# A change to a kernel

A Trainium2 kernel in raw Bass. Each change is traced through the code before it is run; then its result is given, and at the end why.

## The inputs

From the reference program:

~~~python
D_MODEL = 1024
BATCH = 1
SEQ = 512
DEPTH = 2
RMS_EPS = 1e-6
LN_EPS = 1e-5
MIX_WIDTH = D_MODEL
POOL_WIDTH = MIX_WIDTH // 2
POOL_WINDOWS = (2, 4, 8, 16)
POOL_GROUPS = len(POOL_WINDOWS)
POOL_GROUP_DIM = POOL_WIDTH // POOL_GROUPS
SSM_WIDTH = MIX_WIDTH - POOL_WIDTH
SSM_GROUP_DIM = 16
SSM_GROUPS = SSM_WIDTH // SSM_GROUP_DIM
SSM_STATE = 64
DT_MIN = 0.001
DT_MAX = 0.1
CONV_CHANNELS = D_MODEL
CONV_KERNEL = 31
N_EVEN = (DEPTH + 1) // 2
N_ODD = DEPTH // 2
HEAD_DIM = 64
D_FF = 2816
ROPE_THETA = 10000.0
NORM_EPS = 1e-6
NEG_INF = -1e30
A_HEADS = 4
A_VDIM = 2 * HEAD_DIM
A_OUT = A_HEADS * A_VDIM
A_QBLOCK = 128
A_SIZES = (2 * A_HEADS * HEAD_DIM, 2 * A_HEADS * HEAD_DIM, A_OUT)
A_COLS = sum(A_SIZES)
B_HEADS = 8
B_DIM = B_HEADS * HEAD_DIM
B_W_RANK = 64
B_A_RANK = 64
B_G_RANK = 128
B_GN_EPS = 64e-5
B_SIZES = (B_DIM, B_DIM, B_DIM, B_W_RANK, B_A_RANK, B_G_RANK)
B_COLS = sum(B_SIZES)
AB_COLS = A_COLS + B_COLS
C_HEADS = 8
C_KV_GROUPS = 2
CMP_BLOCK = 32
def setup_inputs(seed=0):
    out = dict(first_inputs(seed))
    for name, value in second_inputs(seed + 1).items():
        if name != "x":
            out[name + "_2"] = value
    return out
def setup_inputs(seed=0):
    import zlib
    import numpy as np
    out = dict(_drawn_inputs(seed))
    spreads = {}
    factors = {'ssm_a_re': 64.0,
     'conv_ln_b': 4.896,
     'ffa_norm_2': 4.165,
     'ffb_norm_2': 5.979,
     'diff_subln_2': 21.805,
     'rwkv_a0_2': 3.754,
     'rwkv_kk_2': 5.02,
     'rwkv_ka_2': 2.889,
     'rwkv_lnw_2': 33.538,
     'rwkv_lnb_2': 34.207,
     'nsa_pe_k_2': 64.0,
     'nsa_pe_v_2': 34.576,
     'mlstm_conv_b_2': 64.0,
     'mlstm_ig_b_2': 64.0,
     'mlstm_norm_2': 64.0,
     'final_norm_2': 7.474,
     'ssm_b_re': 2.973,
     'ssm_b_im': 2.998,
     'ssm_c_re': 2.967,
     'ssm_c_im': 2.964,
     'cd_w_in_2': 4.65,
     'cd_w_out_2': 3.624,
     'nsa_w1_k_2': 8.0,
     'nsa_w2_k_2': 8.0,
     'nsa_w1_v_2': 5.131,
     'nsa_w2_v_2': 3.847,
     'mlstm_conv_w_2': 8.0,
     'mlstm_fg_b_2': 8.0}
    for name, (base, spread) in spreads.items():
        noise = np.random.default_rng([zlib.crc32(name.encode()), seed]).standard_normal(out[name].shape)
        drawn = base * np.exp(spread * noise) if base else spread * noise
        out[name] = jnp.asarray(drawn.astype(out[name].dtype))
    for name, factor in factors.items():
        out[name] = (out[name] * factor).astype(out[name].dtype)
    return out
~~~

## The kernel

This version passes the check below. Parts that the changes do not touch are left out, as marked.

~~~python
from contextlib import ExitStack
import math
import numpy as np
import concourse.bass as bass
from concourse import mybir
F32 = mybir.dt.float32
FR = mybir.dt.float32r
I32 = mybir.dt.int32
ACT = mybir.ActivationFunctionType
ALU = mybir.AluOpType
AX = mybir.AxisListType.X
MUL, ADD, SUB, MAX, MIN = ALU.mult, ALU.add, ALU.subtract, ALU.max, ALU.min
P = 128
T = 512
# ... lines 15 to 17 left out
NR, NH = 2, 4
# ... lines 19 to 45 left out
class Count:
    def __init__(self, sem):
        self.sem, self.n, self.value = sem, 0, {}
    def up(self, *names, by=1):
        self.n += by
        for name in names:
            self.value[name] = self.n
        return self.sem, by
# ... lines 54 to 57 left out
    def now(self):
# ... lines 59 to 67 left out
    def wait_ge(self, sem, value):
        if value > self.met.get(sem.name, 0):
            self.met[sem.name] = value
            self.e.wait_ge(sem, value)
class Done:
    def then_inc(self, sem, by):
        return self
class Counting:
    def wait_ge(self, sem, value):
        return None
    def dma_start(self, out, in_):
        return Done()
# ... lines 80 to 83 left out
    def activation(self, out, in_, func, bias=0.0, scale=1.0, accum_out=None):
        return Done()
    def tensor_tensor(self, out, a, b, op):
        return Done()
# ... lines 88 to 91 left out
    def tensor_copy(self, out, a):
        return Done()
# ... lines 94 to 101 left out
class Pair:
    def __init__(self, hi, lo):
        self.hf, self.h = hi
        self.lf, self.l = lo
    def part(self, f):
        return Pair((f(self.hf), f(self.h)), (f(self.lf), f(self.l)))
    def cols(self, a, n):
        return self.part(lambda z: z[:, a:a + n])
class Kernel:
    def __init__(self, nc, io, ctx):
        self.nc, self.io = nc, io
        def sem(name):
# ... lines 114 to 120 stand in the diff
        self.cst = ctx.enter_context(nc.sbuf_tensor("cst", [P, NCONST], F32))
        self.base = (nc.sbuf_base + 31) // 32 * 32
        self.total = 53215 - NCOL - NCONST - 160
        mem = self.mem = ctx.enter_context(nc.sbuf_tensor("mem", [P, self.total], F32))
# ... lines 125 to 134 left out
        at = 12288
# ... lines 136 to 142 left out
        self.sq, self.ss, self.rstd = self.nb[0:2], self.nb[2], self.nb[3]
# ... lines 144 to 147 left out
        self.weights, self.first = weight_order(io)
        self.even, self.odd, self.hidden, self.ab, self.cd = Even(self), Odd(self), Hidden(self), Ab(self), Cd(self)
# ... lines 150 to 152 left out
        self.counts = {}
# ... lines 154 to 157 left out
        self.P, self.V, self.A, self.G = (self.counts[n] for n in "PVAG")
        if kind is Guess:
            self.bank = {}
        self.held, self.cycle, self.at = {}, list(range(8)), 0
# ... lines 162 to 170 left out
    def pc(self, name, i=0, n=1):
        return self.prm[:, COL[name] + i:COL[name] + i + n]
# ... lines 173 to 175 left out
    def acc(self, *name):
        return self.ps[:, self.bank.get(name if len(name) > 1 else name[0], 0), :]
# ... lines 178 to 195 left out
    def __init__(self, K, top=0):
        self.K, self.top = K, top
# ... lines 198 to 208 left out
def weight_order(io):
    out, first = [], {}
    def rows(name, which, n=1024, at=0, i=None, gpsimd=False):
        a = io[name] if i is None else io[name][i]
        for o in which:
            out.append((a[o, :, at:at + n], n, gpsimd))
# ... lines 215 to 217 left out
    first[0] = len(out)
# ... lines 219 to 222 left out
    first[1] = len(out)
# ... lines 224 to 227 left out
    def swiglu(s, n, i):
        first[s] = len(out)
# ... lines 230 to 232 left out
        for o in range(8):
            rows(n + "_down", [o], at=0, i=i)
            rows(n + "_down", [o], at=1024, i=i)
            rows(n + "_down", [o], 768, at=2048, i=i)
    swiglu(3, "ffa", 0)
    first[4] = len(out)
    rows("w_ab", [8 + j for j in MIXED])
    rows("w_ab", range(8))
    by_token("w_av", T)
    rows("w_ab_out", range(8), 512)
    rows("w_ab_out", range(8), 512, at=512)
# ... lines 244 to 253 stand in the diff
        out.append(nsa[o])
    by_token("w_cv", 280)
    out += nsa[6:]
    rows("w_cd_out", range(8))
    swiglu(8, "ffb", 1)
    return out, first
# ... lines 260 to 270 left out
def tt(w, out, a, b, op, *names):
    w.wait_ge(*w.own.now)
    w.e.tensor_tensor(out, a, b, op).then_inc(*w.own.up(*names))
def ts(w, out, a, s0, s1, op0, op1, *names):
    w.wait_ge(*w.own.now)
    if op1 is None:
        w.e.tensor_scalar(out, a, s0, None, op0).then_inc(*w.own.up(*names))
    else:
        w.e.tensor_scalar(out, a, s0, s1, op0, op1).then_inc(*w.own.up(*names))
def stt(w, out, a, s, b, op0, op1, *names):
    w.wait_ge(*w.own.now)
    w.e.scalar_tensor_tensor(out=out, in0=a, scalar=s, in1=b, op0=op0, op1=op1).then_inc(*w.own.up(*names))
def recip(w, out, a, *names):
    w.wait_ge(*w.own.now)
    w.e.reciprocal(out, a).then_inc(*w.own.up(*names))
def copy(w, out, a, *names):
    w.wait_ge(*w.own.now)
    w.e.tensor_copy(out, a).then_inc(*w.own.up(*names))
def memset(w, out, value, *names):
    w.wait_ge(*w.own.now)
    w.e.memset(out, value).then_inc(*w.own.up(*names))
def reduce(w, out, a, op, *names):
    w.wait_ge(*w.own.now)
    w.e.tensor_reduce(out, a, AX, op).then_inc(*w.own.up(*names))
def scan(w, out, a, b, init, op0, op1, *names):
    w.wait_ge(*w.own.now)
    w.e.tensor_tensor_scan(out, a, b, init, op0, op1).then_inc(*w.own.up(*names))
def act(w, out, a, func, *names, bias=0.0, scale=1.0, accum_out=None):
    w.wait_ge(*w.own.now)
# ... lines 300 to 303 left out
def weights_hi(K, w, upto):
    K_A = K.A
    while K.made_hi < min(upto, len(K.weights)):
        c = K.made_hi
        n = K.weights[c][1]
        w.wait_ge(*K.counts[f"raw{c % NR}"][c])
        if c >= NH:
            w.wait_ge(*K.P["w", c - NH])
        w.e.activation(K.wts[c % NH].h[:, 0:n], K.raws[c % NR][:, 0:n], ACT.Copy).then_inc(*K_A.up(("w", c)))
        K.made_hi += 1
def weights_lo(K, w, upto):
    while K.made_lo_v < min(upto, len(K.weights)):
        c = K.made_lo_v
        n, gpsimd = K.weights[c][1:]
        if not gpsimd:
            t = K.wts[c % NH].cols(0, n)
            w.wait_ge(*K.A["w", c])
            w.e.tensor_tensor(t.l, K.raws[c % NR][:, 0:n], t.hf, SUB).then_inc(*K.V.up(("w", c)))
        K.made_lo_v += 1
def weights_lo_gpsimd(K, w, upto):
    while K.made_lo_g < min(upto, len(K.weights)):
        c = K.made_lo_g
        n, gpsimd = K.weights[c][1:]
        if gpsimd:
            t = K.wts[c % NH].cols(0, n)
            w.wait_ge(*K.A["w", c])
            w.e.tensor_tensor(t.l, K.raws[c % NR][:, 0:n], t.hf, SUB).then_inc(*K.G.up(("w", c)))
# ... lines 331 to 336 left out
def linear(K, w, name, n_out, kt, xs, ready, emptied_by):
    for o in range(n_out):
        acc = K.take(w, (name, o), emptied_by)
        for k0 in range(0, kt, 8):
            c, ap = next_weights(K, w)
            per = min(8, kt - k0)
            for k in range(k0, k0 + per):
                count, event = ready(k)
                w.wait_ge(*count[event])
                done = mm3(w.e, acc, ap.cols((k - k0) * P, P), xs[k], k == 0, k == kt - 1)
            ends = [(name, o)] if k == kt - 1 else []
            done.then_inc(*K.P.up(("w", c), *ends))
        yield o
# ... lines 350 to 363 left out
def square_scalar(K, w, s, k, ss, sq, scale=1.0):
    if k > 2:
        w.wait_ge(*K.G["ss", s, k - 2])
    w.e.activation(sq[k % 2] if k else ss, K.x[:, k, :], ACT.Square, scale=scale).then_inc(*K.A.up(("sq", s, k)))
def square_gpsimd(K, w, s, k, ss, sq):
    if k:
        w.wait_ge(*K.A["sq", s, k])
        w.wait_ge(*K.G.now)
        w.e.tensor_tensor(ss, ss, sq[k % 2], ADD).then_inc(*K.G.up(("ss", s, k)))
def gained_scalar(K, w, s, k, gain):
    w.e.activation(K.h[k].h, K.x[:, k, :], ACT.Copy, scale=gain(k)).then_inc(*K.A.up(("h", s, k)))
def gained_vector(K, w, s, k, gain):
    w.wait_ge(*K.A["h", s, k])
    w.e.scalar_tensor_tensor(out=K.h[k].l, in0=K.x[:, k, :], scalar=gain(k), in1=K.h[k].hf, op0=MUL,
                             op1=SUB).then_inc(*K.V.up(("h", s, k)))
def norm_tensor(K, w, s, ss):
    acc = K.take(w, ("ms", s), K.V)
    w.wait_ge(*K.G["ss", s, 7])
    mm(w.e, acc, K.cc("ones"), ss, True, True).then_inc(*K.P.up(("ms", s)))
def norm_columns_tensor(K, w, s):
    acc = K.take(w, ("msT", s), K.V)
# ... lines 385 to 387 left out
def rstd_vector(K, w, name, out, acc, scale, eps):
    w.wait_ge(*K.P[name])
    w.wait_ge(*K.V.now)
    w.e.tensor_scalar(out, acc, scale, eps, MUL, ADD).then_inc(*K.V.up(name))
    w.wait_ge(*K.V.now)
    w.e.reciprocal(out, out).then_inc(*K.V.up(("inverse", name)))
def rstd_scalar(K, w, name, out):
    w.wait_ge(*K.V["inverse", name])
    w.e.activation(out, out, ACT.Sqrt).then_inc(*K.A.up(("rstd", name)))
def enter_vector(K, w, s, columns=False):
# ... lines 398 to 401 left out
    w.wait_ge(*K.A["rstd", ("ms", s)])
def enter_scalar(K, w, s, columns=False):
# ... lines 404 to 408 left out
    acc = K.take(w, ("msT", s), K.V)
# ... lines 410 to 416 left out
    acc = K.take(w, "final_factor", K.V)
# ... lines 418 to 437 left out
    for _ in linear(K, w, ("x", s), 8, kt, xs, ready, K.V):
        pass
def out_vector(K, w, s, chunks, nxt, gain, factor=None):
    for o in range(9):
        if o < 8:
            weights_lo(K, w, chunks(o) + 3)
            w.wait_ge(*K.P[("x", s), o])
            acc = K.acc(("x", s), o)
            if factor is None:
                w.e.tensor_tensor(K.x[:, o, :], acc, K.x[:, o, :], ADD).then_inc(*K.V.up((("x", s), o)))
            else:
                w.e.scalar_tensor_tensor(out=K.x[:, o, :], in0=acc, scalar=factor, in1=K.x[:, o, :], op0=MUL,
                                         op1=ADD).then_inc(*K.V.up((("x", s), o)))
        if o and gain is not None:
            gained_vector(K, w, nxt, o - 1, gain)
def out_scalar(K, w, s, chunks, nxt, gain):
    for o in range(8):
        weights_hi(K, w, chunks(o) + 3)
        w.wait_ge(*K.V[("x", s), o])
        if gain is not None:
            gained_scalar(K, w, nxt, o, gain)
        square_scalar(K, w, nxt, o, K.ss, K.sq)
def out_gpsimd(K, w, s, chunks, nxt, summed=8):
    for o in range(summed):
        weights_lo_gpsimd(K, w, chunks(o) + 3)
        square_gpsimd(K, w, nxt, o, K.ss, K.sq)
# ... lines 464 to 467 left out
        at = K.area + m.top
# ... lines 469 to 477 left out
        at = K.area + m.top
        self.cos, self.sin = m.flat(2048), m.flat(2048)
# ... lines 480 to 489 left out
        self.turned, self.crossed = small[:, 0:512], small[:, 512:1024]
# ... lines 491 to 508 left out
def even_tensor(K, w):
    E, e = K.even, w.e
    K.ring(0, 1, 2, 3, 4, 5, 6, 7)
    h_ready = lambda k: (K.V, ("h", 0, k))
# ... lines 513 to 530 left out
        acc = K.take(w, ("InT", n), K.A)
# ... lines 532 to 557 left out
        acc = K.take(w, ("mixed", o), K.V)
# ... lines 559 to 562 left out
    for _ in linear(K, w, "even_val", 4, 4, E.us2, us_ready, K.V):
        pass
    for _ in linear(K, w, "even_gate", 4, 4, E.us2, us_ready, K.A):
# ... lines 566 to 568 left out
    E, e = K.even, w.e
# ... lines 570 to 580 left out
    E, e = K.even, w.e
    acc = K.take(w, ("s5", tl), K.A)
# ... lines 583 to 604 left out
    E = K.even
# ... lines 606 to 616 left out
    E = K.even
# ... lines 618 to 640 left out
    E = K.even
# ... lines 642 to 674 left out
    for _ in range(3):
# ... lines 676 to 684 left out
    E = K.even
# ... lines 686 to 706 left out
def even_scan(K, w, tl):
    E = K.even
    z, co, si = (E.part(a, tl) for a in (E.z, E.cos, E.sin))
    turned, crossed = E.turned, E.crossed
# ... lines 711 to 722 left out
    E = K.even
    w.wait_ge(*K.P["even_u", o])
    acc, factor = positions(K.acc("even_u", o)), positions(K.rstd)
    tt(w, E.us[:, o, :].rearrange("p (j c) -> p j c", j=LC), acc, factor, MUL, ("even_u", o))
def even_z_vector(K, w, o):
    E = K.even
# ... lines 729 to 732 left out
    E = K.even
# ... lines 734 to 754 left out
    E = K.even
# ... lines 756 to 817 left out
    E = K.even
    at = slice(16 * half, 16 * half + 16)
# ... lines 820 to 825 left out
    E = K.even
# ... lines 827 to 835 left out
    E, e = K.even, w.e
# ... lines 837 to 909 left out
    E, e = K.even, w.e
# ... lines 911 to 916 left out
    E, e = K.even, w.e
# ... lines 918 to 952 left out
        at = K.area + m.top
# ... lines 954 to 960 left out
        at = K.area + m.top
# ... lines 962 to 967 left out
def odd_tensor(K, w):
    E, e = K.odd, w.e
    K.ring(0, 1, 2, 3, 4, 5, 6)
    h_ready = lambda k: (K.V, ("h", 1, k))
# ... lines 972 to 989 left out
    for _ in range(3):
# ... lines 991 to 997 left out
    acc = K.take(w, "ln_factor", K.V)
    w.wait_ge(*K.V["spread"])
    mm(e, acc, K.cc("ones"), E.spread, True, True).then_inc(*K.P.up("ln_factor"))
    for _ in zed:
# ... lines 1002 to 1004 left out
    E = K.odd
    acc = K.take(w, ("taps", o), K.V)
# ... lines 1007 to 1017 left out
    E, e = K.odd, w.e
# ... lines 1019 to 1043 left out
    E, e = K.odd, w.e
# ... lines 1045 to 1108 left out
def diags_scalar(K, w, o):
    E = K.odd
    for k in range(on_vector(o), 31):
        before = E.turn(o, k) - NDIAG
# ... lines 1113 to 1116 left out
        w.e.activation(d.l, K.cc("ident"), ACT.Copy, scale=E.taps.lf[:, i:i + 1]).then_inc(*K.A.up(("diags", o)))
def odd_z_scalar(K, w, o):
    E = K.odd
    w.wait_ge(*K.V["odd_z", o])
    w.e.activation(E.z[:, o, :], E.z[:, o, :], ACT.Silu).then_inc(*K.A.up(("odd_z", o)))
def odd_scalar(K, w):
    E, e = K.odd, w.e
    c = K.first[1]
    w.wait_ge(*K.V["even_y2", 7])
    e.dma_start(K.cst[:, LATE:NCONST], K.io["consts1"]).then_inc(*K.counts["consts1"].up("landed", by=16))
    e.activation(E.taps.h, K.pc("conv_w", 0, 248), ACT.Copy).then_inc(*K.A.up("taps_high"))
# ... lines 1128 to 1130 left out
    for o in range(8):
# ... lines 1132 to 1135 left out
        w.wait_ge(*K.G["pads"])
        w.wait_ge(*K.V["g", o])
        e.activation(E.gp[o % 2].h[:, 30:PADW], E.g[o % 3][:, 30:PADW], ACT.Copy).then_inc(*K.A.up(("g_high", o)))
    weights_hi(K, w, c + 20)
    odd_z_scalar(K, w, 0)
    for k in range(8):
        w.wait_ge(*K.V["centred", k])
        if k > 2:
            w.wait_ge(*K.G["deviation", k - 2])
# ... lines 1145 to 1153 left out
    for k in range(9):
# ... lines 1155 to 1161 left out
        if k:
            w.wait_ge(*K.V["odd_y", k - 1])
            e.activation(E.y2[k - 1].h, E.c[:, k - 1, :], ACT.Copy).then_inc(*K.A.up(("odd_y2", k - 1)))
# ... lines 1165 to 1170 left out
        square_scalar(K, w, 3, o, K.ss, K.sq, scale=K.pc("final_norm", o))
def odd_gpsimd(K, w):
    E = K.odd
# ... lines 1174 to 1189 left out
def swiglu_tensor(K, w, s):
    K.ring(0, 1, 2, 3, 4, 5, 6, 7)
    h_ready = lambda k: (K.V, ("h", s, k))
    gate = linear(K, w, ("gate", s), FF, 8, K.h, h_ready, K.V)
    up = linear(K, w, ("up", s), FF, 8, K.h, h_ready, K.V)
# ... lines 1195 to 1202 left out
def between_vector(K, w):
    weights_lo(K, w, K.first[3] + 3)
    once, both = K.hidden.rstd1, K.rstd
# ... lines 1206 to 1211 left out
    w.wait_ge(*K.A["rstd", ("ms", 3)])
def swiglu_vector(K, w, s, nxt, gain):
# ... lines 1214 to 1218 left out
    for o in range(FF):
# ... lines 1220 to 1222 left out
        if o > 2:
            w.wait_ge(*K.G["hid", s, o - 3])
        tt(w, t, K.acc(("gate", s), o), K.rstd, MUL, (("gate", s), o))
        weights_lo(K, w, c + 2 * o + 4)
        if s == 3 and 1 <= o <= 8:
            w.wait_ge(*K.A["rstd", ("ms", 2)])
            stt(w, K.x[:, o - 1, :], K.x[:, o - 1, :], K.pc("final_norm", o - 1), K.hidden.rstd1, MUL, MUL)
        w.wait_ge(*K.P[("up", s), o])
        w.wait_ge(*K.G["factor", s, o])
        tt(w, t, K.acc(("up", s), o), t, MUL, (("up", s), o))
    out_vector(K, w, s, lambda o: c + 2 * FF + 3 * o + 2, nxt, gain, 0.5)
def swiglu_scalar(K, w, s, nxt, gain):
# ... lines 1235 to 1238 left out
    for o in range(FF):
# ... lines 1240 to 1245 left out
        w.e.activation(K.hidden.hid[o].h, t, ACT.Copy).then_inc(*K.A.up(("hid", s, o)))
    out_scalar(K, w, s, lambda o: c + 2 * FF + 3 * o + 2, nxt, gain)
def swiglu_gpsimd(K, w, s, nxt):
    w.wait_ge(*K.A["rstd", ("ms", s)])
    for o in range(FF):
        t = K.nb[o % 3]
        w.wait_ge(*K.A["silu", s, o])
        w.e.tensor_tensor(t, t, K.rstd, MUL).then_inc(*K.G.up(("factor", s, o)))
        w.wait_ge(*K.A["hid", s, o])
        w.e.tensor_tensor(K.hidden.hid[o].l, t, K.hidden.hid[o].hf, SUB).then_inc(*K.G.up(("hid", s, o)))
    out_gpsimd(K, w, s, lambda o: K.first[s] + 2 * FF + 3 * o + 2, nxt, 7 if nxt == 9 else 8)
NC = 16
def rope_tensor(K, w, name, o, raw, n):
    acc = K.take(w, (name, "turned", o), K.V)
    w.wait_ge(*K.A[name, o])
    mm(w.e, acc[:, 0:n], K.cc("rot"), raw[:, 0:n], True, True).then_inc(*K.P.up((name, "turned", o)))
def rope_scalar(K, w, name, o, raw, n):
    w.wait_ge(*K.P[name, o])
    w.e.activation(raw[:, 0:n], K.acc(name, o)[:, 0:n], ACT.Copy).then_inc(*K.A.up((name, o)))
def rope_vector(K, w, name, o, dst, tmp, n, cos, sin):
    raw, prod = tmp[0][:, 0:n], tmp[1][:, 0:n]
    w.wait_ge(*K.A[name, o])
    tt(w, dst, raw, cos, MUL)
# ... lines 1269 to 1274 stand in the diff
        self.AR = m.flat(4 * 1024).rearrange("p (a t c s) -> p a t c s", a=4, t=NT, c=2)
        at = K.area + m.top
        self.BK = m.flat(4 * 1024).rearrange("p (a t c s) -> p a t c s", a=4, t=NT, c=2)
# ... lines 1278 to 1286 left out
        at = K.area + m.top
# ... lines 1288 to 1292 left out
        raw = m.flat(2 * (T + 1))
        self.raw = [raw[:, 0:T + 1], raw[:, T + 1:2 * T + 2]]
# ... lines 1295 to 1298 left out
        self.rope = [self.raw[0], self.raw[1]]
        self.cos, self.sin, self.prod = K.nb[0], K.nb[1], K.nb[2]
# ... lines 1301 to 1305 left out
        self.blocks = spare.rearrange("p (b z) -> p b z", b=2)[:, :, 0:512].rearrange("p b (j t) -> p b j t", t=32)
# ... lines 1307 to 1314 left out
        self.G = H[:, 0:4096].rearrange("p (a c k) -> p a c k", a=4, c=NC)
# ... lines 1316 to 1346 left out
        self.turned = turned
# ... lines 1348 to 1357 left out
    E, cols = K.ab, slice(a * P, (a + 1) * P)
# ... lines 1359 to 1361 left out
        acc = K.take(w, (name, a), K.A)
        mm(w.e, acc, E.w2[r, cols], E.wa[r, :], True, True).then_inc(*K.P.up((name, a)))
def ab_heads_tensor(K, w, name, source, ready):
    acc = K.take(w, ("ms", name), K.V)
# ... lines 1366 to 1369 left out
def ab_spread_tensor(K, w, name, a, factors):
    acc = K.take(w, (name, a), K.V)
    w.wait_ge(*K.A["rstd", ("ms", name)])
    mm(w.e, acc, K.cc("rows", P * a, P)[0:8, :], factors[0:8, :], True, True).then_inc(*K.P.up((name, a)))
def ab_bonus_tensor(K, w, a):
    acc = K.take(w, ("bonus", a), K.V)
# ... lines 1376 to 1378 left out
    E = K.ab
# ... lines 1380 to 1386 left out
def ab_attention_tensor(K, w):
    E, e = K.ab, w.e
    w.wait_ge(*K.A["av", 3])
    w.wait_ge(*K.V["k", "rope", 3])
# ... lines 1391 to 1427 left out
def ab_tensor(K, w):
    E, e = K.ab, w.e
    K.ring(0, 1, 2, 3, 4, 5)
    h_ready = lambda k: (K.V, ("h", 4, k))
    n = 0
    for n, _ in enumerate(linear(K, w, "rwkv", 14, 8, K.h, h_ready, K.V)):
# ... lines 1434 to 1437 left out
            ab_heads_tensor(K, w, "kk", E.be, lambda a: K.A["kk2", a])
# ... lines 1439 to 1442 left out
            ab_spread_tensor(K, w, "kk", (8, 9, 12, 13).index(n), E.factors)
# ... lines 1444 to 1449 left out
    for first, name in ((0, "q"), (4, "k")):
        for o, _ in enumerate(linear(K, w, name, 4, 8, K.h, h_ready, K.A)):
# ... lines 1452 to 1487 left out
        S = E.state(c)
# ... lines 1489 to 1505 left out
        acc = K.take(w, ("mean", a), K.V)
        w.wait_ge(*K.V["yb", a])
        mm(e, acc, K.cc("bones"), E.vf[:, a, :], True, True).then_inc(*K.P.up(("mean", a)))
    for _ in range(3):
# ... lines 1510 to 1516 left out
        acc = K.take(w, ("gate", a), K.V)
# ... lines 1518 to 1522 left out
    E, e = K.ab, w.e
    a, t, z = i // 4, i % 4, E.units[i % 3]
    acc = K.take(w, ("turn", i), K.A, bank=0)
# ... lines 1526 to 1540 left out
    acc = K.take(w, ("rh", i), K.A, bank=3)
# ... lines 1542 to 1549 left out
    acc = K.take(w, ("uw", i), K.A, bank=3)
# ... lines 1551 to 1553 left out
        at = P + P * par
# ... lines 1555 to 1582 left out
    E = K.ab
# ... lines 1584 to 1594 left out
    E = K.ab
# ... lines 1596 to 1604 left out
def ab_lower_vector(K, w, a):
    E = K.ab
    w.wait_ge(*K.P["L", a])
    both = K.ps[:, 6:8, :].rearrange("p r (t s) -> p r t s", t=NT)
    for q in range(4):
        rows = slice(32 * q, 32 * q + 32)
# ... lines 1611 to 1615 left out
    E = K.ab
# ... lines 1617 to 1640 left out
    E = K.ab
# ... lines 1642 to 1661 left out
    E = K.ab
# ... lines 1663 to 1675 left out
    E = K.ab
    c = K.first[4]
    enter_vector(K, w, 4, columns=True)
# ... lines 1679 to 1785 left out
    E = K.ab
    w.wait_ge(*K.A["y2b", a])
    tt(w, E.y2b[a].l, E.vf[:, a, :], E.y2b[a].hf, SUB, ("y2b", a))
def ab_rope_vector(K, w, n):
    E = K.ab
    name, o = ("q", n) if n < 4 else ("k", n - 4)
    dst = E.q if n < 4 else E.k
    rope_vector(K, w, name, o, dst[:, o, :], (E.rope[o % 2], E.prod), T, E.cos, E.sin)
def rwkv_b_vector(K, w, i):
    E = K.ab
# ... lines 1796 to 1810 left out
    E = K.ab
# ... lines 1812 to 1819 left out
    E, e = K.ab, w.e
# ... lines 1821 to 1848 left out
    E = K.ab
# ... lines 1850 to 1861 left out
    E, e = K.ab, w.e
# ... lines 1863 to 1878 left out
def ab_scalar(K, w):
    E, e = K.ab, w.e
    c = K.first[4]
    enter_scalar(K, w, 4, columns=True)
    w.wait_ge(*K.P[("x", 3), 7])
    e.dma_start(E.w2, K.io["w2a2"]).then_inc(*K.counts["w2a2"].up("landed", by=16))
    w.wait_ge(*K.V["columns"])
    for n in range(14):
# ... lines 1887 to 1889 left out
        e.activation(E.shifted(j), v4(E.raw[n % 2][:, 1:T + 1]), ACT.Copy, scale=E.mu1[:, j:j + 1]).then_inc(
            *K.A.up(("own", n)))
        if 2 <= n < 6:
            a = n - 2
            w.wait_ge(*K.V["mixed_in", a])
            e.activation(E.al(a), E.ka(a), ACT.Copy, scale=K.pc("kk", a)).then_inc(*K.A.up())
            w.wait_ge(*K.A.now)
# ... lines 1897 to 1916 left out
    for o in range(8):
# ... lines 1918 to 1921 left out
        if o == 0:
            w.wait_ge(*K.P["rate", 3])
            e.dma_start(E.g2, K.io["g2"]).then_inc(*K.counts["g2"].up("landed", by=16))
# ... lines 1925 to 1929 left out
    for t in range(4):
        w.wait_ge(*K.P["av", t])
        e.activation(E.vt[:, t, :], K.acc("av", t), ACT.Copy, scale=K.rT[:, t:t + 1]).then_inc(*K.A.up(("av", t)))
    ab_attention_scalar(K, w)
    weights_hi(K, w, c + 28)
    for i in range(18):
        if 1 <= i < 17:
            z = E.units[(i - 1) % 3]
            w.wait_ge(*K.P["rh", i - 1])
            e.activation(z.rh, K.acc("rh", i - 1)[:, 0:128], ACT.Copy).then_inc(*K.A.up(("rh", i - 1)))
        if i < 16:
# ... lines 1941 to 1944 left out
            e.activation(z.turned, acc[:, 0:256], ACT.Copy).then_inc(*K.A.up())
            if i == 0:
                w.wait_ge(*K.counts["shuffle"]["d2"])
            for k in range(4):
                e.activation(z.masked[:, k, :], acc[:, 256:512], ACT.Copy, scale=K.cc("cm", k, 1)).then_inc(
# ... lines 1950 to 1952 left out
        if 1 <= i < 17:
            z = E.units[(i - 1) % 3]
            w.wait_ge(*K.P["uw", i - 1])
            e.activation(z.uw, K.acc("uw", i - 1)[:, 128:384], ACT.Copy, scale=-1.0).then_inc(*K.A.up(("uw", i - 1)))
        if i == 1:
            for hd in range(4):
                w.wait_ge(*K.V["spread", hd])
                e.activation(E.y2a[hd].h, E.ya[:, hd, :], ACT.Copy).then_inc(*K.A.up(("y2a", hd)))
        if i >= 2:
            a, t = (i - 2) // 4, (i - 2) % 4
            w.wait_ge(*K.V["ar", i - 2])
            e.activation(E.vf[:, a, t * P:(t + 1) * P], K.acc("R", i - 2)[:, 128:256], ACT.Copy).then_inc(
                *K.A.up(("R", i - 2)))
            w.wait_ge(*K.P["N", i - 2])
            e.activation(E.N[:, a, 4 * t:4 * t + 4, :],
                         K.acc("N", i - 2)[:, 0:256].rearrange("p (c k) -> p c k", c=4), ACT.Copy).then_inc(
# ... lines 1969 to 1978 left out
    for a in range(4):
        w.wait_ge(*K.V["gate", a])
        e.activation(E.y2b[a].h, E.vf[:, a, :], ACT.Copy).then_inc(*K.A.up(("y2b", a)))
# ... lines 1982 to 1988 left out
def ab_gpsimd(K, w):
    E, e = K.ab, w.e
# ... lines 1991 to 1993 left out
    S = K.counts["shuffle"]
    w.wait_ge(*K.V["L", 3])
    e.dma_start(d1.rearrange("c s u t -> (c s) u t"), E.L).then_inc(*S.up("d1", by=16))
    w.wait_ge(*S["d1"])
    for q in range(4):
        e.dma_start(E.M[32 * q:32 * q + 32, :, :], d1[q].rearrange("s u t -> u s t")).then_inc(*S.up("M", by=16))
    w.wait_ge(*K.V["inverse"])
    e.dma_start(d2.rearrange("c u s t -> (c u) s t"), E.M).then_inc(*S.up("d2", by=16))
# ... lines 2002 to 2006 left out
    for i in range(16):
# ... lines 2008 to 2011 left out
        if i > 2:
            w.wait_ge(*K.V["G", i - 3])
# ... lines 2014 to 2017 left out
class Cd:
    def __init__(self, K):
        m = Area(K)
        at = K.area
        early = Area(K)
        self.KCX = early.flat(1024).rearrange("p (j n) -> p j n", j=16)
        self.VCX = early.flat(1024).rearrange("p (j n) -> p j n", j=16)
        self.CX = early.pairs(2, 1024)
        raw = early.flat(2 * (T + 3)).rearrange("p (k n) -> p k n", k=2)
        self.raw = [raw[:, 0, :], raw[:, 1, :]]
        self.pads = raw[:, :, 0:3]
        self.rope = [(raw[:, i, 0:T], K.nb[i]) for i in range(2)]
        m.flat(16 * T)
        self.y2 = K.pairs(at, at + 8 * T, 8)
# ... lines 2032 to 2037 stand in the diff
        self.s1 = self.cos
        rows = m.tiles(4)
        self.gr = rows[:, 0, :]
        self.sp, self.lf, self.Fr = (rows[32:36, k, :] for k in (1, 2, 3))
        self.F0, self.C0, self.G0 = (rows[0:4, k, :] for k in (1, 2, 3))
# ... lines 2043 to 2055 left out
        self.pc = [H[:, 6144 + 256 * i:6400 + 256 * i].rearrange("p (u n) -> p u n", u=8) for i in range(2)]
# ... lines 2057 to 2066 left out
def cd_tensor(K, w):
    E, e = K.cd, w.e
    K.ring(0, 1, 2, 3, 4, 5)
    h_ready = lambda k: (K.V, ("h", 7, k))
    for _ in linear(K, w, "gates", 1, 8, K.h, h_ready, K.V):
# ... lines 2072 to 2079 left out
    for o in linear(K, w, "og", 4, 8, K.h, h_ready, K.V):
        if o == 1:
            acc = K.take(w, "cT", K.V)
            w.wait_ge(*K.V["C0"])
            for t in range(NT):
# ... lines 2085 to 2091 stand in the diff
    for i in range(8):
        if i < 4:
            next(cq)
        elif i < 6:
            next(ck)
# ... lines 2097 to 2106 stand in the diff
    out_tensor(K, w, 7, E.y2, 8, lambda k: (K.V, ("cd_y2", k)))
def compress_tensor(K, w, kv, n):
    E = K.cd
    if n == 0:
        for o in range(2):
            K.take(w, ("cx", 2 * kv + o), K.A, bank=6 + o)
    c, ap = next_weights(K, w)
    w.wait_ge(*K.V["CX", kv])
# ... lines 2115 to 2118 left out
    done.then_inc(*K.P.up(("w", c), *([("cx", 2 * kv), ("cx", 2 * kv + 1)] if n == 3 else [])))
def compressed_tensor(K, w, part):
    E, e = K.cd, w.e
# ... lines 2122 to 2124 left out
        acc = K.take(w, "vcm", K.A, bank=6)
# ... lines 2126 to 2131 left out
        acc = K.take(w, ("kcm", 0), K.A, bank=6)
# ... lines 2133 to 2141 left out
    E, e = K.cd, w.e
# ... lines 2143 to 2145 left out
        acc = K.take(w, ("Grow", hd), K.A)
# ... lines 2147 to 2174 left out
    acc = K.take(w, "n2", K.V, bank=7)
# ... lines 2176 to 2184 left out
        acc = K.take(w, ("F", hd), K.V, bank=2 * (turn % 2) + c)
# ... lines 2186 to 2188 left out
    E, e = K.cd, w.e
# ... lines 2190 to 2240 left out
def cd_vector(K, w):
    E = K.cd
    c = K.first[7]
    enter_vector(K, w, 7, columns=True)
# ... lines 2245 to 2249 left out
    one = K.cst[:, CC["ones"]:CC["ones"] + 1]
    F0, G0, C0 = E.F0, E.G0, E.C0
    s1 = E.s1
    for o in range(4):
# ... lines 2254 to 2256 left out
        if o < 2:
            w.wait_ge(*K.G["pads_cd"])
# ... lines 2259 to 2278 left out
    for o in range(4):
        weights_lo(K, w, c + 5 + o + 3)
        w.wait_ge(*K.P["og", o])
        tt(w, E.og[:, o, :], K.acc("og", o), K.rstd, MUL, ("og", o))
        if o == 2:
            w.wait_ge(*K.P["cT"])
            copy(w, E.cT, K.acc("cT")[:, 0:16], "cT")
    for t in range(4):
        weights_lo(K, w, c + 9 + t + 3)
    w.wait_ge(*K.A["qk", 3])
    for o in range(2):
# ... lines 2290 to 2327 stand in the diff
        i = 2 * kv + o
        w.wait_ge(*K.P["cx", i])
        copy(w, E.pb[:, i:i + 1], K.acc("cx", i)[:, 62:63], ("pb", i))
def mlstm_vector(K, w):
    E = K.cd
    for j in range(9):
# ... lines 2334 to 2349 left out
        if j == 3:
            rope_vector(K, w, "kcm", 0, E.kcm, E.rope[0], 31, K.cc("ccos"), K.cc("csin"))
            w.wait_ge(*K.G["vcm_zeros"])
# ... lines 2353 to 2359 left out
    E = K.cd
# ... lines 2361 to 2364 left out
    E = K.cd
# ... lines 2366 to 2379 left out
    E = K.cd
    if part == 0:
        both = pair_of(K, 7 + 3 * p)
# ... lines 2383 to 2389 left out
def nsa_vector(K, w):
    E = K.cd
    for i in range(33):
        if i < 32:
# ... lines 2394 to 2398 left out
            w.wait_ge(*K.V.now)
# ... lines 2400 to 2428 left out
def compressed_scores_vector(K, w, q):
    E = K.cd
# ... lines 2431 to 2435 left out
    w.wait_ge(*K.V.now)
# ... lines 2437 to 2439 left out
    E = K.cd
    pc, sums, f = E.pc[q % 2], E.cst[q % 2][:, 8:16], E.cst[q % 2][:, 16:24]
# ... lines 2442 to 2447 left out
def cd_scalar(K, w):
    E, e = K.cd, w.e
# ... lines 2450 to 2453 left out
    enter_scalar(K, w, 7, columns=True)
# ... lines 2455 to 2458 left out
    act(w, E.sp, E.sp, ACT.Exp, scale=-1.0)
    act(w, E.sp, E.sp, ACT.Ln, "softplus", bias=1.0)
    for o in range(4):
        weights_hi(K, w, c + 1 + o + 3)
        w.wait_ge(*K.V["conved", o])
        e.activation(E.qk[:, o, :], E.s1, ACT.Silu).then_inc(*K.A.up(("qk", o)))
    for o in range(4):
        weights_hi(K, w, c + 5 + o + 3)
        w.wait_ge(*K.V["og", o])
        e.activation(E.og[:, o, :], E.og[:, o, :], ACT.Sigmoid).then_inc(*K.A.up(("og", o)))
    for t in range(4):
        weights_hi(K, w, c + 9 + t + 3)
# ... lines 2471 to 2504 stand in the diff
        i = 2 * kv + o
        w.wait_ge(*K.V["pb", i])
        w.e.activation(E.hidn[:, i, :], K.acc("cx", i)[:, 0:62], ACT.Gelu_apprx_tanh, bias=E.pb[:, i:i + 1]).then_inc(
            *K.A.up(("gelu", i), ("cx", i)))
def mlstm_scalar(K, w):
    E, e = K.cd, w.e
    for hd in range(4):
        w.wait_ge(*K.P["Grow", hd])
        e.activation(E.gm[hd], K.acc("Grow", hd), ACT.Copy).then_inc(*K.A.up(("Grow", hd)))
    w.wait_ge(*K.V["cT"])
    for j in range(8):
# ... lines 2516 to 2532 left out
        if j == 1:
            w.wait_ge(*K.P["vcm"])
            w.wait_ge(*K.G["vcm_zeros"])
            for g in range(2):
                r, n = slice(32 * g, 32 * g + 31), slice(64 * g, 64 * g + 64)
                e.activation(E.vcm[r, n], K.acc("vcm")[r, n], ACT.Copy).then_inc(*K.A.up("vcm"))
# ... lines 2539 to 2546 left out
    E = K.cd
# ... lines 2548 to 2550 left out
def mlstm_out_scalar(K, w, p):
    E = K.cd
    for hd in (2 * p, 2 * p + 1):
        w.wait_ge(*K.V["F", hd])
        w.e.activation(E.y2[hd].h, E.og[:, hd, :], ACT.Copy).then_inc(*K.A.up(("cd_y2", hd)))
def nsa_scalar(K, w):
    E, e = K.cd, w.e
    a = E.gr[0:4, :]
    for i in range(34):
# ... lines 2560 to 2571 left out
        for q in range(4):
# ... lines 2573 to 2576 left out
            if i == first_of(q) + 2:
                w.wait_ge(*K.P["cpt", q])
                e.activation(E.ptc[q % 2][0:64, :], K.acc("cpt", q)[0:64, :], ACT.Copy).then_inc(*K.A.up(("cpt", q)))
        if 2 <= i < 34:
# ... lines 2581 to 2585 left out
            e.activation(E.pt[u % 2][:, :, 0:n], K.ps[:, 4:6, 0:n], ACT.Copy).then_inc(
# ... lines 2587 to 2595 left out
def nsa_out_scalar(K, w, q):
    w.wait_ge(*K.P["oc", q])
    w.e.activation(K.cd.y2[4 + q].h, K.acc("oc", q), ACT.Copy).then_inc(*K.A.up(("cd_y2", 4 + q)))
def cd_gpsimd(K, w):
    E = K.cd
    w.wait_ge(*K.P[("x", 6), 7])
    memset(w, E.pads, 0.0, "pads_cd")
    copy(w, E.KCX[:, :, 62:63], K.pc("pe_k", 0, 16).unsqueeze(2))
    copy(w, E.VCX[:, :, 62:63], K.pc("pe_v", 0, 16).unsqueeze(2))
    memset(w, E.KCX[:, :, 63:64], 0.0)
# ... lines 2606 to 2612 stand in the diff
        if c >= NR:
            w.wait_ge(*K.lo_count(c - NR)["w", c - NR])
        dst = K.raws[c % NR][:, 0:n]
        if len(src.shape) == 3:
            dst = dst.rearrange("p (a b) -> p a b", a=src.shape[1])
        e.dma_start(dst, src).then_inc(*K.counts[f"raw{c % NR}"].up(c, by=16))
        if c == 0:
            for k in range(8):
                e.dma_start(K.x[:, k, :], K.io["x"][:, k, :]).then_inc(*K.counts[f"x{k}"].up("landed", by=16))
    for k in range(8):
        w.wait_ge(*K.V["final", 9, k])
        e.dma_start(K.io["out"][:, k, :], K.x[:, k, :]).then_inc(*K.counts["out"].up("landed", by=16))
# ... lines 2625 to 2651 left out
def scalar(K, e):
    w = Waits(e, K.A)
    e.dma_start(K.prm[:, 0:FIRST], K.io["params0"]).then_inc(*K.counts["params0"].up("landed", by=16))
    e.dma_start(K.cst[:, 0:LATE], K.io["consts"]).then_inc(*K.counts["consts"].up("landed", by=16))
# ... lines 2656 to 2678 left out
        K = Kernel(nc, io, ctx)
# ... lines 2680 to 2688 left out
def _constants():
# ... lines 2690 to 2694 left out
    i = np.arange(P)
    put("ident", np.eye(P))
    put("ones", np.ones((P, P)))
    put("bones", (i[:, None] // 64 == i[None, :] // 64))
# ... lines 2699 to 2711 stand in the diff
    ends = 16 * np.arange(31) + 31
    a, b = tabs(ends)
    put("ccos", a)
    put("csin", b)
    put("negmask", np.where(i[None, :] <= i[:, None], 0.0, NEG))
    t = np.arange(T).reshape(4, P)
    put("cmpmask", np.concatenate([np.where(np.append(ends, T)[None, :] <= t[k][:, None], 0.0, NEG) for k in range(4)], 1))
    put("cmprow", (t.T >= 31))
    same = i[:, None] // 32 == i[None, :] // 32
# ... lines 2721 to 2736 left out
        for half in range(2):
# ... lines 2738 to 2747 left out
def _w(a):
    k, m = a.shape
    return np.ascontiguousarray(a.reshape(k // P, P, m // P, P).transpose(2, 1, 0, 3)).reshape(m // P, P, k)
def _col(v):
    return np.ascontiguousarray(v.reshape(-1, P).T)
def _layout(i):
# ... lines 2754 to 2795 left out
    for n in ("ffa", "ffb"):
        for m in ("gate", "up", "down"):
            out[f"{n}_{m}"] = np.stack([_w(a) for a in i[f"{n}_{m}_2"]])
    ab = i["ab_w_in_2"][0]
    out["w_ab"] = _w(np.concatenate([ab[:, :1024], ab[:, 1536:]], 1))
    out["w_av"] = np.ascontiguousarray(ab[:, 1024:1536]).reshape(8, P, 512)
    out["w_ab_out"] = _w(i["ab_w_out_2"][0])
    out["w2a2"] = np.concatenate([i["rwkv_w2_2"][0], i["rwkv_a2_2"][0]], 0)
    out["g2"] = np.ascontiguousarray(i["rwkv_g2_2"][0])
    cd = i["cd_w_in_2"][0]
    qc = cd[:, :512].reshape(1024, 2, 4, 64).transpose(0, 2, 1, 3).reshape(1024, 512)
    kc, vc, ks, vs, kw, vw = [cd[:, 512 + 128 * k:640 + 128 * k] for k in range(6)]
# ... lines 2808 to 2818 stand in the diff
    out["nsa_w1"] = np.ascontiguousarray(w1.transpose(0, 1, 3, 2, 4)).reshape(2, 4, P, 1024)
    w2 = np.stack([i["nsa_w2_k_2"][0], i["nsa_w2_v_2"][0]]).reshape(4, P, 64)
    out["nsa_w2"] = np.ascontiguousarray(w2.transpose(1, 0, 2)).reshape(P, 256)
    wo = i["cd_w_out_2"][0]
    oc = wo[:512].reshape(2, 4, 64, 1024).transpose(1, 0, 2, 3).reshape(512, 1024)
    out["w_cd_out"] = _w(np.concatenate([wo[512:], oc], 0))
# ... lines 2825 to 2836 left out
~~~

## The check

Each version is built for the chip and then run in the instruction-level simulator with its race detector on. The run must end, and the outputs must be finite and agree with the reference within bounds. A version can fail by a data race, a semaphore race, a deadlock, NaN or inf, wrong values, a read of memory that it has not written, or a refusal by the build. The simulator fills memory that was never written with NaN and refuses most reads of bytes that still belong to an earlier tile.

## Change 1, to the kernel above

~~~diff
--- before.py
+++ after.py
@@ -114,7 +114,7 @@
             return ctx.enter_context(nc.semaphore(name))
         self.sems = [sem(n) for n in ("tensor_sums", "vector_out", "scalar_out", "gpsimd_out")]
         inputs = ("consts", "consts1", "params0", "params", "x0", "x1", "x2", "x3", "x4", "x5", "x6", "x7", "ssm_bc", "pool_w", "w2a2", "g2", "nsa_w2")
-        moved = ["raw0", "raw1", "shuffle", "out", "lag_zeros", "lags_out", "lags_in"]
+        moved = ["raw0", "raw1", "shuffle", "turned0", "turned1", "other0", "other1", "out", "lag_zeros", "lags_out", "lags_in"]
         moved += [f"{n}{tl}" for n in ("u_out", "u_in", "y_out", "y_in") for tl in range(4)]
         self.dma_sems = {n: sem(f"{n}_landed") for n in inputs + tuple(moved)}
         self.prm = ctx.enter_context(nc.sbuf_tensor("prm", [P, NCOL], F32))
@@ -244,10 +244,10 @@
     swiglu(5, "ffb", 0)
     swiglu(6, "ffa", 1)
     first[7] = len(out)
-    rows("w_cd", [18])
-    rows("w_cd", range(10, 18))
+    rows("w_cd", [16])
+    rows("w_cd", range(8, 16))
     by_token("w_dv", T)
-    rows("w_cd", range(6, 10))
+    rows("w_cd", range(6, 8))
     nsa = [(io["nsa_w1"][kv, c], 1024, False) for kv in range(2) for c in range(4)]
     for o in range(6):
         rows("w_cd", [o])
@@ -1269,6 +1269,18 @@
     w.wait_ge(*K.P[name, "turned", o])
     tt(w, prod, K.acc(name, "turned", o)[:, 0:n], sin, MUL, (name, "turned", o))
     tt(w, dst, dst, prod, ADD, (name, "rope", o))
+def turn_gpsimd(K, w, name, o, raw, turned, which):
+    w.wait_ge(*K.A[name, o])
+    for r in range(4):
+        a = 32 * (r ^ 1)
+        w.e.dma_start(turned[32 * r:32 * r + 32, :], raw[a:a + 32, 0:T]).then_inc(
+            *K.counts[f"turned{which}"].up((name, o), by=16))
+def turned_vector(K, w, name, o, dst, raw, turned, which, cos, sin):
+    w.wait_ge(*K.A[name, o])
+    w.e.tensor_tensor(dst, raw[:, 0:T], cos, MUL).then_inc(*K.V.up())
+    w.wait_ge(*K.counts[f"turned{which}"][name, o])
+    w.e.tensor_tensor(turned, turned, sin, MUL).then_inc(*K.V.up())
+    tt(w, dst, dst, turned, ADD, (name, "rope", o))
 class Ab:
     def __init__(self, K):
         m = Area(K)
@@ -2032,6 +2044,8 @@
         self.sq = [K.mem[:, at + T * k:at + T * k + T] for k in range(4, 8)]
         self.q = m.tiles(4)
         self.kk = m.tiles(2)
+        self.kv, self.vk = (self.q[:, 2 + k, :] for k in range(2)), (self.kk[:, k, :] for k in range(2))
+        self.kv, self.vk = list(self.kv), list(self.vk)
         self.vt = m.flat(NT * 280).rearrange("p (t c) -> p t c", t=NT)
         self.qk, self.dv, self.og = m.tiles(4), m.tiles(4), m.tiles(4)
         self.cos, self.sin = m.flat(T), m.flat(T)
@@ -2085,7 +2099,7 @@
                 done = tr(K, e, acc[:, 4 * t:4 * t + 4], E.C0[:, t * P:(t + 1) * P])
             done.then_inc(*K.P.up("cT"))
     linear_tok(K, w, "dv", T, K.h, h_ready, K.A)
-    for _ in linear(K, w, "blocks", 4, 8, K.h, h_ready, K.V):
+    for _ in linear(K, w, "blocks", 2, 8, K.h, h_ready, K.V):
         pass
     cq = linear(K, w, "cq", 4, 8, K.h, h_ready, K.A)
     ck = linear(K, w, "ck", 2, 8, K.h, h_ready, K.A)
@@ -2097,10 +2111,6 @@
         elif i == 6:
             linear_tok(K, w, "cv", 280, K.h, h_ready, K.A)
         compress_tensor(K, w, i // 4, i % 4)
-        if i < 4:
-            rope_tensor(K, w, "cq", i, E.rope[i % 2][0], T)
-        elif i < 6:
-            rope_tensor(K, w, "ck", i - 4, E.rope[i % 2][0], T)
     mlstm_tensor(K, w)
     nsa_tensor(K, w)
     K.ring(0, 1, 2, 3, 4, 5, 6, 7)
@@ -2290,38 +2300,42 @@
         ts(w, E.qk[:, o, :], E.qk[:, o, :], 0.125, None, MUL, None)
     stt(w, E.cos, K.cc("cos"), 0.125, K.rstd, MUL, MUL)
     stt(w, E.sin, K.cc("sin"), 0.125, K.rstd, MUL, MUL)
-    turned = K.rstd.rearrange("p (n s) -> p s n", s=16)
-    for o in range(4):
+    for o in range(2):
         weights_lo(K, w, c + 13 + o + 3)
         w.wait_ge(*K.P["blocks", o])
-        z, g = (E.KCX, E.VCX)[o // 2], o % 2
-        src = K.acc("blocks", o).rearrange("p (n s) -> p s n", s=16)
-        for half in range(2):
-            r = slice(64 * half, 64 * half + 64)
-            for lo in range(2):
-                tt(w, z[r, 8 * lo:8 * lo + 8, 31 * g:31 * g + 31], src[r, half:16:2, lo:lo + 31],
-                   turned[r, half:16:2, lo:lo + 31], MUL, ("blocks", o))
-    for kv, z in enumerate((E.KCX, E.VCX)):
-        w.wait_ge(*K.A["CX", kv])
-        tt(w, E.CX[kv].l, z.rearrange("p j n -> p (j n)"), E.CX[kv].hf, SUB, ("CX", kv))
+        w.e.tensor_tensor(E.kv[o], K.acc("blocks", o), K.rstd, MUL).then_inc(*K.V.up(("blocks", o)))
     for o in range(6):
-        weights_lo(K, w, c + 17 + 2 * o + 3)
+        weights_lo(K, w, c + 15 + 2 * o + 3)
+        if o < 2:
+            z = (E.KCX, E.VCX)[o]
+            w.wait_ge(*K.A["CX", o])
+            tt(w, E.CX[o].l, z.rearrange("p j n -> p (j n)"), E.CX[o].hf, SUB, ("CX", o))
         if o == 4:
             compress_vector(K, w, 0)
-            ts(w, E.cos, E.cos, 8.0, None, MUL, None)
-            ts(w, E.sin, E.sin, 8.0, None, MUL, None)
-        name, dst = ("cq", E.q[:, o, :]) if o < 4 else ("ck", E.kk[:, o - 4, :])
-        rope_vector(K, w, name, o % 4, dst, E.rope[o % 2], T, E.cos, E.sin)
-        weights_lo(K, w, c + 17 + 2 * o + 4)
-    weights_lo(K, w, c + 37)
+        if o == 5:
+            cd_keys_vector(K, w)
+        if o:
+            cd_rope_vector(K, w, o - 1)
+        weights_lo(K, w, c + 15 + 2 * o + 4)
+    cd_rope_vector(K, w, 5)
+    weights_lo(K, w, c + 35)
     w.wait_ge(*K.A["gates_c"])
     seen = E.gt.rearrange("p t (h r) -> p t h r", r=3)[:, :, :, 0]
     tt(w, seen, seen, b(K.cc("cmprow"), [P, NT, 8], 2), MUL)
     compress_vector(K, w, 1)
     mlstm_vector(K, w)
-    weights_lo(K, w, c + 39)
+    weights_lo(K, w, c + 37)
     nsa_vector(K, w)
-    out_vector(K, w, 7, lambda o: c + 35 + o, 8, lambda k: K.pc("ffb_norm", 8 + k))
+    out_vector(K, w, 7, lambda o: c + 33 + o, 8, lambda k: K.pc("ffb_norm", 8 + k))
+def cd_keys_vector(K, w):
+    E = K.cd
+    ts(w, E.cos, E.cos, 8.0, None, MUL, None)
+    ts(w, E.sin, E.sin, 8.0, None, MUL, None)
+    w.wait_ge(*K.V.now)
+def cd_rope_vector(K, w, o):
+    E = K.cd
+    name, dst = ("cq", E.q[:, o, :]) if o < 4 else ("ck", E.kk[:, o - 4, :])
+    turned_vector(K, w, name, o % 4, dst, *E.rope[o % 2], o % 2, E.cos, E.sin)
 def compress_vector(K, w, kv):
     E = K.cd
     for o in range(2):
@@ -2471,34 +2485,34 @@
     for t in range(4):
         w.wait_ge(*K.P["dv", t])
         e.activation(E.dv[:, t, :], K.acc("dv", t), ACT.Copy, scale=K.rT[:, t:t + 1]).then_inc(*K.A.up(("dv", t)))
-    for o in range(4):
+    for o in range(2):
         weights_hi(K, w, c + 13 + o + 3)
-    w.wait_ge(*K.G["pe_cols"])
-    for kv, z in enumerate((E.KCX, E.VCX)):
-        w.wait_ge(*K.V["blocks", 2 * kv + 1])
-        e.activation(E.CX[kv].h, z.rearrange("p j n -> p (j n)"), ACT.Copy).then_inc(*K.A.up(("CX", kv)))
     for o in range(6):
-        weights_hi(K, w, c + 17 + 2 * o + 3)
+        weights_hi(K, w, c + 15 + 2 * o + 3)
+        if o < 2:
+            z = (E.KCX, E.VCX)[o]
+            w.wait_ge(*K.G["blocks", o])
+            e.activation(E.CX[o].h, z.rearrange("p j n -> p (j n)"), ACT.Copy).then_inc(*K.A.up(("CX", o)))
         if o == 4:
             compress_scalar(K, w, 0)
         name = "cq" if o < 4 else "ck"
         if o > 1:
             w.wait_ge(*K.V["cq" if o < 6 else "ck", "rope", o - 2])
         rope_scalar(K, w, name, o % 4, E.rope[o % 2][0], T)
-        weights_hi(K, w, c + 17 + 2 * o + 4)
+        weights_hi(K, w, c + 15 + 2 * o + 4)
     for t in range(4):
-        weights_hi(K, w, c + 29 + t + 3)
+        weights_hi(K, w, c + 27 + t + 3)
     for t in range(4):
         w.wait_ge(*K.P["cv", t])
         e.activation(E.vt[:, t, :], K.acc("cv", t)[:, 0:280], ACT.Copy, scale=K.rT[:, t:t + 1]).then_inc(*K.A.up(("cv", t)))
     w.wait_ge(*K.A.now)
     e.activation(E.gt, E.vt[:, :, 256:280], ACT.Sigmoid).then_inc(*K.A.up("gates_c"))
-    weights_hi(K, w, c + 37)
+    weights_hi(K, w, c + 35)
     compress_scalar(K, w, 1)
     mlstm_scalar(K, w)
-    weights_hi(K, w, c + 39)
+    weights_hi(K, w, c + 37)
     nsa_scalar(K, w)
-    out_scalar(K, w, 7, lambda o: c + 35 + o, 8, lambda k: K.pc("ffb_norm", 8 + k))
+    out_scalar(K, w, 7, lambda o: c + 33 + o, 8, lambda k: K.pc("ffb_norm", 8 + k))
 def compress_scalar(K, w, kv):
     E = K.cd
     for o in range(2):
@@ -2606,7 +2620,27 @@
     memset(w, E.VCX[:, :, 63:64], 0.0, "pe_cols")
     memset(w, E.vcm, 0.0)
     memset(w, E.kcd, 0.0, "vcm_zeros")
-    out_gpsimd(K, w, 7, lambda o: K.first[7] + 35 + o, 8)
+    for o in range(2):
+        blocks_gpsimd(K, w, o)
+    for o in range(6):
+        turn_gpsimd(K, w, "cq" if o < 4 else "ck", o % 4, *E.rope[o % 2], o % 2)
+    out_gpsimd(K, w, 7, lambda o: K.first[7] + 33 + o, 8)
+def blocks_gpsimd(K, w, o):
+    E, e = K.cd, w.e
+    z = (E.KCX, E.VCX)[o]
+    w.wait_ge(*K.V["blocks", o])
+    landed = K.counts[f"other{o}"]
+    for half in range(2):
+        e.dma_start(E.vk[o][64 * half:64 * half + 64, :], E.kv[o][64 - 64 * half:128 - 64 * half, :]).then_inc(
+            *landed.up("landed", by=16))
+    for other in range(2):
+        if other:
+            w.wait_ge(*landed["landed"])
+        src = (E.kv, E.vk)[other][o].rearrange("p (n s) -> p s n", s=16)
+        for half in range(2):
+            r, g = slice(64 * half, 64 * half + 64), half ^ other
+            for lo in range(2):
+                copy(w, z[r, 8 * lo:8 * lo + 8, 31 * g:31 * g + 31], src[r, half:16:2, lo:lo + 31], ("blocks", o))
 def sync(K, e):
     w = Waits(e, K.P)
     for c, (src, n, _) in enumerate(K.weights):
@@ -2699,13 +2733,13 @@
     R = np.zeros((P, P), f)
     for b in (0, 64):
         for d in range(32):
-            R[b + d + 32, b + d] = -1
+            R[b + d + 32, b + d] = 1
             R[b + d, b + d + 32] = 1
     put("rot", R)
     inv = (10000.0 ** (-np.arange(0, 64, 2, dtype=f) / 64)).astype(f)
     def tabs(pos):
         ang = pos.astype(f)[None, :] * np.tile(inv, 4)[:, None]
-        return np.cos(ang), np.sin(ang)
+        return np.cos(ang), np.sin(ang) * np.where(i % 64 < 32, -1, 1)[:, None]
     a, b = tabs(np.arange(T))
     put("cos", a)
     put("sin", b)
@@ -2808,11 +2842,10 @@
     cg = cd[:, 1280:1304]
     dq, dk, dv_ = cd[:, 1304:1560], cd[:, 1560:1816], cd[:, 1816:2328]
     di, df, dog = cd[:, 2328:2332], cd[:, 2332:2336], cd[:, 2336:2848]
-    dup = [np.concatenate([z[:, 64 * g:64 * g + 64]] * 2, 1) for z in (kc, vc) for g in range(2)]
     ifg = np.zeros((1024, P), f)
     ifg[:, 0:4] = di
     ifg[:, 32:36] = df
-    out["w_cd"] = _w(np.concatenate([qc, ks, kw] + dup + [dq, dk, dog, ifg], 1))
+    out["w_cd"] = _w(np.concatenate([qc, ks, kw, kc, vc, dq, dk, dog, ifg], 1))
     out["w_cv"] = np.ascontiguousarray(np.concatenate([vs, vw, cg], 1)).reshape(8, P, 280)
     out["w_dv"] = np.ascontiguousarray(dv_).reshape(8, P, 512)
     w1 = np.stack([i["nsa_w1_k_2"][0], i["nsa_w1_v_2"][0]]).reshape(2, 4, 4, P, 256)
~~~

### Trace

1. Hunks in order.
- Semaphores `turned0/1` and `other0/1` are added.
- The `w_cd` row order changes to 16, 8..15, 6..7.
- `turn_gpsimd` and `turned_vector` are added.
- `kv`/`vk` alias q tiles 2,3 and kk tiles 0,1.
- The tensor engine runs 2 "blocks" outputs and loses six `rope_tensor` calls.
- Vector and scalar get new loops, and chunk bases drop by 2.
- Gpsimd gets `blocks_gpsimd` and six turns.
- `rot` loses its minus sign and `sin` gains it.
- `_layout` drops `dup`.

2. Weight columns. The new `w_cd` is qc (tiles 0-3), ks 4, kw 5, kc 6, vc 7, dq/dk 8-11, dog 12-15, ifg 16. `rows("w_cd", [16])` is the gates, `range(8, 16)` is qk and og, and `range(6, 8)` is kc, vc. Chunks: 1+8+4+2 = 15, so cq starts at c+15. Six pairs end at c+27, cv takes four to c+31, `nsa[6:]` takes c+31 and c+32, and the output starts at c+33. Every shifted constant matches.

3. Rotation sign. Formerly out[b+d] = -raw[b+d+32], times +sin. Now the swap is unsigned and `np.where(i % 64 < 32, -1, 1)` makes sin negative on the low rows, so the product is equal. `csin` comes from the same `tabs`, so kcm through `rot` also agrees. The Ab lines that fill its sin are left out; the printed `rope_vector` multiplies by `sin` after `rot`, consistent with the signed table. In the DMA form, r = 0,1,2,3 reads from 32,0,96,64, the same swap inside each 64.

4. Block content. Tile kv[0] holds group 0 on partitions 0-63 and group 1 on 64-127. other=0: half 0 gives g=0 with even positions, half 1 gives g=1 with odd positions. other=1 reads vk, whose halves are swapped: half 0 gives g=1 even, half 1 gives g=0 odd. Source `[r, half:16:2, lo:lo+31]` is 64 x 8 x 31 and the destination matches. Together columns 0..61 are filled for all 16 j on all partitions. Columns 62 and 63 come from earlier gpsimd writes, so waiting on `K.G["blocks", o]` covers the removed `pe_cols` wait.

5. Can the vk read beat its DMA? Two DMAs raise `other{o}` to 32, and `w.wait_ge(*landed["landed"])` names that last value. The Trainium skill's DMA page says only the full increment means the data has landed; two in flight are safe here because the total of both is awaited.

6. Does q tile 2 get overwritten while kv[0] is still read? `cd_rope_vector(2)` runs in vector trip o=3. In trips 0 and 1 vector waited for `K.A["CX", o]`, after scalar's `K.G["blocks", o]`, whose value is the last copy. Each copy waits for `w.own.now`. The swap DMAs landed before the second set. kk tile 0 is overwritten only by rope(4). Ordered.

7. Turned buffers. For o=0, four DMAs bring `turned0` to 64; o=2 gives 128, ck 0 gives 192. `turned1` is the same. Could DMAs of o=2 satisfy the wait for 64? They follow A[cq,2], and scalar waits `K.V["cq","rope",0]` before that write; that event follows vector's wait for 64. So no. The same chain stops raw[0] being rewritten while DMAs read it, and stops nb[0] being refilled while vector reads it. For o=0 and 1, gpsimd has waited for V["blocks",1], later than the printed users of nb in the conv stage.

8. Same-engine vector hazards. The first two operations of `turned_vector` have no own wait. They read cos/sin, written before the CX `tt` whose own wait covers them. The first writes dst, the second writes turned; they are disjoint, and the final `tt` waits for both. `cd_keys_vector` scales cos and sin by 8 before rope(4), the first key, then waits `K.V.now`. Rope(3), the last query, ran one trip earlier with 0.125.

9. Deadlock, trips by hand.
- Trip 0: scalar makes hi through c+17 (needs P w c+13), waits for G blocks 0, writes CX0, then waits for P cq 0 (chunk c+15). Vector makes lo through c+17 first, then CX0 lo; tensor's compress chunk c+16 can run.
- Trip 1: hi c+19 needs P w c+15, fine. Rope(0) on vector needs A cq 0, already issued, and gpsimd's turn, reached after both blocks, which need only V blocks 0 and 1.
- Trip 2: scalar needs V rope 0, completed before vector's trip 1 asks for lo c+20.
- Trip 4: scalar waits for pb 0,1; vector needs P cx, whose last chunk is c+22, lo made by trip 3 (limit c+24).
- Trip 5: scalar needs cq rope 3, done in vector trip 4. Rope(5) needs chunk c+25, lo made in trip 4 (limit c+27).

10. Gpsimd is now held until turn 5 before `out_gpsimd`. A chunk flagged gpsimd among dv or cv would stall. `rows` and nsa use False here; `by_token`'s flag is in left-out lines.

11. PSUM. "blocks" banks are released by V["blocks",o], cq/ck by A[name,o]. The removed `turned` takes shift only the ring position, and `acc` looks up banks by name. Gpsimd now reads only SBUF, as the Trainium skill's PSUM page demands. Its copies keep source and destination partitions equal, at starts 0 and 64. DMAs move equal shapes between F32 tiles.

12. Memory. Early regions end at 1024+1024+4096+1030 = 7174 words, under the 8192 where q begins, so kv does not touch KCX, CX or raw. The old hidden tiles there were last read before P ("x",6), awaited before.

13. Forecast: the riskiest new access is the gpsimd DMA into nb[o%2] while vector uses the previous turn. It is closed by scalar's `w.wait_ge(*K.V["cq" if o < 6 else "ck", "rope", o - 2])` ahead of the A event gpsimd awaits. No fault follows from the printed lines; left-out users of nb, `by_token` and Ab's sin remain a small risk.

Verdict before the run: it passes the check (chance of passing: 82 in 100).

### Result

The version passed the check. It also gave the right result on a Trainium2 chip.

## Why change 1 passed

A near version failed with a data race:

~~~text
RaceCondition: Serialization hazard (Pool instruction with Q7 core 4 writing SBUF partitions 64-79 then Pool instruction with Q7 core 0 writing SBUF partitions 64-79): the earlier instruction is Pool instruction #250 and engine Pool is only synchronized with Pool instructions through #249 when the current instruction issues; two Q7 cores both reading, or both writing, the same 16 SBUF partitions at the same time can corrupt data and hang the Pool engine (seen on trn2 hardware). Make the Pool engine wait for the earlier instruction's completion before it issues the current one.
Earlier instruction:
[cut]
~~~

From that version to this one:

~~~diff
--- before.py
+++ after.py
@@ -2641,6 +2641,5 @@
             r, g = slice(64 * half, 64 * half + 64), half ^ other
             for lo in range(2):
-                e.tensor_copy(z[r, 8 * lo:8 * lo + 8, 31 * g:31 * g + 31], src[r, half:16:2, lo:lo + 31]).then_inc(
-                    *K.G.up(("blocks", o)))
+                copy(w, z[r, 8 * lo:8 * lo + 8, 31 * g:31 * g + 31], src[r, half:16:2, lo:lo + 31], ("blocks", o))
 def sync(K, e):
     w = Waits(e, K.P)
~~~

The closest place is the Pool copies in `blocks_gpsimd`. The message gives the rule: two Pool instructions may not have different Q7 cores both reading, or both writing, the same 16 partitions unless Pool waits for the earlier one to complete. Cores are counted from the operand's start partition. A copy with `half` = 1 covers `slice(64, 128)`, so core 0 serves 64-79. In a Pool instruction starting at partition 0 and reaching past 64, core 4 serves them.

The near version issued `e.tensor_copy(...)` with no wait. Its message names exactly this: core 4, then core 0, both writing 64-79, with Pool synchronized only through #249 and not #250. The earlier instruction is cut off. It is likely `memset(w, E.kcd, 0.0, "vcm_zeros")`, the last printed Pool write before the copies, whose own wait reached its predecessor. The half 0 copies cover 0-63 and have no core 4. The two writes need not share bytes; sharing the partitions is enough.

Here `copy(w, ...)` runs `w.wait_ge(*w.own.now)` first, so each copy waits for all earlier Pool compute. `V["blocks", o]` orders Vector before Pool, not Pool after Pool. The swapped halves are separately held by `w.wait_ge(*landed["landed"])`, at 32. This version passed in the simulator and gave the right result on the chip; the near version on a chip is not run.

The trace in hindsight. Step 10 says too much. A gpsimd-flagged dv chunk would stall, because Pool waits for `V["blocks", 0]` first. A flagged cv chunk would not: turn 5 waits only for `A["ck", 1]`, which needs no low part of chunks c+27 to c+30, and Pool then makes them in `out_gpsimd`. Step 6 holds the deciding fact, "Each copy waits for `w.own.now`", but uses it for data order. Step 11 notes "starts 0 and 64" without drawing the change of Q7 core, and step 13 ranks the DMA into `nb` as the riskiest, so the Pool core overlap was never examined. Recounted and holding: 15 chunks before cq, output at c+33, 32 on `other{o}`, 64/128/192 on `turned0`, 7174 words under 8192. Steps 3 (Ab's sin), 7 (earlier users of `nb`) and 10 (`by_token`'s flag) rested on left-out lines; the pass settles those doubts for the checked inputs.

To carry over. When a change adds Pool compute instructions on operands that start at another partition than the Pool instructions before them, count the Q7 cores from each start and check for a Pool wait on the earlier completion, even where the bytes differ.
